# A change to a kernel

A Trainium2 kernel in raw Bass. Each change is traced through the code before it is run; then its result is given, and at the end why.

## The inputs

From the reference program:

~~~python
D_MODEL = 1024
BATCH = 1
SEQ = 512
DEPTH = 1
N_HEADS = 16
HEAD_DIM = 64
N_KV_GROUPS = 4
HEADS_PER_GROUP = N_HEADS // N_KV_GROUPS
CMP_BLOCK = 32
CMP_STRIDE = 16
CMP_HIDDEN = 256
SEL_BLOCK = 64
N_SELECT = 16
WINDOW = 512
NSA_Q_BLOCK = 64
FORCE = 1e4
CONV_DIM = D_MODEL
CONV_WIDTH = 3
N_MEM = 256
MEM_HEADS = 4
MEM_HEAD_DIM = D_MODEL // MEM_HEADS
REL_BUCKETS = 32
REL_MAX_DIST = 128
D_FF = 2816
EPS = 1e-6
NEG = -1e30
NSA_WIDTH = N_HEADS * HEAD_DIM
KV_WIDTH = N_KV_GROUPS * HEAD_DIM
MEM_WIDTH = MEM_HEADS * MEM_HEAD_DIM
IN_SPLITS = (NSA_WIDTH, 6 * KV_WIDTH, 3 * N_HEADS, 3 * CONV_DIM, MEM_WIDTH, 3 * D_MODEL)
IN_WIDTH = NSA_WIDTH + 6 * KV_WIDTH + 3 * N_HEADS + 3 * CONV_DIM + MEM_WIDTH + 3 * D_MODEL
DEPTH_2 = 2
HEAD_DIM_2 = D_MODEL // N_HEADS
HD = N_HEADS * HEAD_DIM_2
D_FF_2 = ((8 * D_MODEL + 3 * 256 - 1) // (3 * 256)) * 256
PLE_DIM = 256
BLOCK_Q = 128
N_A = DEPTH_2 // 2
N_B = DEPTH_2 - N_A
_drawn_inputs = setup_inputs
def setup_inputs(seed=0):
    out = dict(first_inputs(seed))
    for name, value in second_inputs(seed + 1).items():
        if name != "x":
            out[name + "_2"] = value
    return out
def setup_inputs(seed=0):
    import zlib
    import numpy as np
    out = dict(_drawn_inputs(seed))
    spreads = {}
    factors = {'q_norm_g': 8.0,
     'k_norm_g': 8.0,
     'cmp_pe_k': 8.0,
     'cmp_pe_v': 4.69,
     'conv_b': 5.753,
     'mem_norm_g': 8.0,
     'mem_q_norm_g': 8.0,
     'mem_k_norm_g': 8.0,
     'ffn2_norm_g': 3.076,
     'attn_norm_g_2': 3.402,
     'shared_norm_g_2': 4.027,
     'shared_b_f_2': 5.988,
     'shared_k_norm_g_2': 8.0,
     'fox_q_norm_g_2': 8.0,
     'ple_norm_g_2': 46.756,
     'ffn_norm_g_2': 4.469}
    for name, (base, spread) in spreads.items():
        noise = np.random.default_rng([zlib.crc32(name.encode()), seed]).standard_normal(out[name].shape)
        drawn = base * np.exp(spread * noise) if base else spread * noise
        out[name] = __import__('jax').numpy.asarray(drawn.astype(out[name].dtype))
    for name, factor in factors.items():
        out[name] = (out[name] * factor).astype(out[name].dtype)
    return out
~~~

## The kernel

This version passes the check below. Parts that the changes do not touch are left out, as marked.

~~~python
from contextlib import ExitStack
import concourse.bass as bass
import numpy as np
from concourse import mybir
F32 = mybir.dt.float32
F32R = mybir.dt.float32r
ACT = mybir.ActivationFunctionType
ALU = mybir.AluOpType
AX = mybir.AxisListType
P = 128
D = 1024
S = 512
NCH = D // P
NTT = S // P
F = 2816
NF = F // P
NH = 16
# ... lines 18 to 20 left out
NCMP = 31
# ... lines 22 to 52 left out
U0, T0, BLOCKS, PLACE = stream_plan()
UNITS = {name: units for name, units, _ in STREAM}
NU = len(BLOCKS)
# ... lines 56 to 77 left out
def build(nc, w8, w11, x_t, mem_t, p_t, vec_d, con_d, wg_d, wf_d, cw1_d, cw2_d, rel_d, hot_d, aug_d, out_t, stop=99):
    es = ExitStack()
    with es:
        def sb(name, shape, dt=F32, stack=es):
            return stack.enter_context(nc.sbuf_tensor(name, shape, dt))
        sems = {}
        def sem(name):
            if name not in sems:
                sems[name] = es.enter_context(nc.semaphore(name))
            return sems[name]
        x = sb("x", [P, NCH, S])
        a_hi = sb("a_hi", [P, NCH, S], F32R)
        a_lo = sb("a_lo", [P, NCH, S], F32R)
        raw = [sb(f"raw{i}", [P, K11 * P]) for i in range(4)]
        w_hi = [sb(f"w_hi{i}", [P, K11 * P], F32R) for i in range(2)]
        w_lo = [sb(f"w_lo{i}", [P, K11 * P], F32R) for i in range(2)]
        rstd = sb("rstd", [P, S])
# ... lines 95 to 106 stand in the diff
        def cst(name, n=P, p=P):
            return con[0:p, CON[name]:CON[name] + n]
        def vcol(name, k=0, n=1):
            return vec[:, VEC[name] + k:VEC[name] + k + n]
        ident = cst("ident")
        with ExitStack() as ph:
            hot = sb("hot", [33, 1024], F32, ph)
            rel = sb("rel", [33, NH], F32, ph)
            table = sb("table", [NH, 1024], F32, ph)
        with ExitStack() as ph:
            h_hi = sb("h_hi", [P, NF, S], F32R, ph)
            h_lo = sb("h_lo", [P, NF, S], F32R, ph)
        with ExitStack() as ph:
# ... lines 120 to 123 left out
            with ExitStack() as ph2:
# ... lines 125 to 138 left out
                with ExitStack() as ph3:
# ... lines 140 to 143 left out
                    cprob = sb("cprob", [P, 2, NTT, NCMP], F32, ph3)
                    cprob_t = sb("cprob_t", [32, S], F32, ph3)
            with ExitStack() as ph2:
# ... lines 147 to 156 left out
                with ExitStack() as ph3:
                    km = sb("km", [P, NCH, NMEM], F32, ph3)
# ... lines 159 to 161 left out
                with ExitStack() as ph3:
                    b_hi = sb("b_hi", [P, NCH, S], F32R, ph3)
                    b_lo = sb("b_lo", [P, NCH, S], F32R, ph3)
        with ExitStack() as ph:
            q2 = sb("q2", [P, NCH, S], F32, ph)
            k2 = sb("k2", [P, NCH, S], F32, ph)
# ... lines 168 to 174 stand in the diff
            with ExitStack() as ph2:
                augq = [sb(f"augq{i}", [2, 2, S], F32, ph2) for i in range(2)]
                augk = [sb(f"augk{i}", [2, 2, S], F32, ph2) for i in range(2)]
                with ExitStack() as ph3:
                    fprob = [sb(f"fprob{i}", [P, 10 * P], F32, ph3) for i in range(2)]
                    fprob_t = sb("fprob_t", [P, NTT, S], F32, ph3)
                with ExitStack() as ph3:
                    wf_raw = sb("wf_raw", [P, NCH * NH], F32, ph3)
                    wf_hi = sb("wf_hi", [P, NCH * NH], F32R, ph3)
                    wf_lo = sb("wf_lo", [P, NCH * NH], F32R, ph3)
# ... lines 185 to 193 stand in the diff
        fcum_d = nc.dram_tensor("forget_cumsum", [NH, S], F32)
        bank = [es.enter_context(nc.psum_tensor(f"bank{i}", [P, 512], F32)) for i in range(8)]
        block = es.enter_context(nc.Block())
        def loop(eng, a, b, body):
            if b - a >= 2:
                with eng.Fori(a, b) as i:
                    body(i)
            elif b > a:
                body(a)
        def groups(eng, name, per, body, ahead=0, first=0):
# ... lines 204 to 215 left out
        def steady(eng, body, run=None):
# ... lines 217 to 219 left out
        class Link:
# ... lines 221 to 229 left out
            def wait(self, n):
                self.eng.wait_ge(self.sem, self.off + n)
            def loop(self, a, b, per, body, run=None):
                start = self.n
                def counted(i):
                    self.n, self.off = start, (i - a) * per
                    body(i)
                    assert self.n - start == per, (self.n - start, per)
                (run or (lambda f: loop(self.eng, a, b, f)))(counted)
                self.n, self.off = start + (b - a) * per, 0
        last_unit, n_updates = {0: (60, 1), 1: (80, 1), 2: (80, 1), 3: (220, 3), 4: (252, 4), 5: (322, 6),
                               6: (354, 7)}.get(stop, (NU, 9))
        split_base = {}
        q = 0
        for nm, n in SPLITS:
            split_base[nm] = q
            q += n
        tiles = {
# ... lines 248 to 260 left out
            "fox_q": [("norm", q2[:, c, :], negfq[:, 0:1], "mean_head", 1) for c in range(8)],
        }
        norm0, sq0, v0, g, n, v = {}, {}, {}, 0, 0, 0
        for nm in tiles:
            norm0[nm], sq0[nm], v0[nm] = g, n, v
            g += sum(1 / t[4] for t in tiles[nm] if t[0] == "norm")
            n += sum(t[0] == "norm" for t in tiles[nm])
            v += sum(t[0] == "v" for t in tiles[nm])
            g = int(g)
        taken0, n = {}, 4
        for nm, units, nk in STREAM:
# ... lines 272 to 279 stand in the diff
        items = [(0, 0, 512), (1, 0, 384), (2, 0, 256), (1, 384, 128)]
        z_ops = [(0, 0, 512), (1, 512, 512), (2, 1024, 256)]
        z_at = [0, 512, 1024, 896]
        p_at = [0, 128, 384, 768]
        @block.sync
        def _(eng):
# ... lines 286 to 292 left out
            for c in range(0, NCH, 2):
                eng.dma_start(x[:, c:c + 2, :], x_t[:, c:c + 2, :]).then_inc(sem(f"x_in{c // 2}"), 16)
            u = 0
            while u < last_unit:
# ... lines 297 to 304 left out
                    for k in range(4):
                        load(u, i, k)
                loop(eng, 0, its, body)
# ... lines 308 to 316 stand in the diff
            def unit(u, off, dst, hi, lo, nk, start=True, stop=True, kbase=0, w0=0, parts=None):
                s = u % 2
                eng.wait_ge(sem("w_lo_ready"), u + off + 1)
                for b in range(nk):
                    w = slice((w0 + b) * P, (w0 + b + 1) * P)
                    if parts is not None:
                        eng.wait_ge(sem("lo_done"), 2 + parts + b + 1)
                    mm(dst, w_hi[s][:, w], hi[:, kbase + b], start=start and b == 0, stop=False)
                    mm(dst, w_lo[s][:, w], hi[:, kbase + b], start=False, stop=False)
                    last = mm(dst, w_hi[s][:, w], lo[:, kbase + b], start=False, stop=stop and b == nk - 1)
                return last
            def mean(name, n=S, b=4):
                eng.wait_ge(sem("sqsum_done"), mean_no[name] + 1)
                mm(bank[b][:, 0:n], cst("mean_d"), sqsum[:, 0:n], start=True, stop=True)\
                    .then_inc(sem("mean_done"), 1)
            def ffn(f, name):
                mean(f"ffn{f}")
                u, q = U0[f"ffn{f}_in"], split_base[f"ffn{f}"]
                def body(i):
                    for k in range(4):
                        if not isinstance(i, int) or i:
                            eng.wait_ge(sem("tmp_ready"), q + 2 * i + k // 2 - 1)
                        unit(u + k, 4 * i, bank[k][:, :], a_hi, a_lo, K8,
                             parts=split_base[f"ffn{f}_norm"] if k == 0 else None).then_inc(sem("unit_done"), 1)
                groups(eng, f"ffn{f}_in", 4, body, first=1)
                v, xb = U0[f"ffn{f}_out"], x0[f"ffn{f}_out"]
                def body(i):
                    for k in range(4):
                        eng.wait_ge(sem("x_done"), xb + 4 * i + k - 3)
                        unit(v + 2 * k, 8 * i, bank[k][:, :], h_hi, h_lo, K11, stop=False,
                             parts=q if k == 0 else None)\
                            .then_inc(sem("unit_done"), 1)
                        unit(v + 2 * k + 1, 8 * i, bank[k][:, :], h_hi, h_lo, K11, start=False, kbase=K11,
                             parts=q + K11 if k == 0 else None)\
                            .then_inc(sem("unit_done"), 1)
                groups(eng, f"ffn{f}_out", 8, body)
            def project(name, hi, lo, n=S, parts=None, midway=None):
# ... lines 354 to 356 left out
                def post():
                    nonlocal g, vn
                    while pending:
                        kind, t, sq = pending.pop(0)
                        if kind == "norm":
                            size = ts[t][4]
                            eng.wait_ge(sem("tile_taken"), taken0[name] + (ended[-2] + 1 if len(ended) >= 2 else 0))
# ... lines 364 to 370 left out
                        else:
                            eng.wait_ge(sem("tile_taken"), taken0[name] + t + 1)
# ... lines 373 to 380 left out
                for t, tile in enumerate(ts):
                    if t == 4 and midway:
                        midway()
                    eng.wait_ge(sem("tile_taken"), taken0[name] + t - 3)
                    last = unit(u + t, 0, bank[t % 4][:, 0:n], hi, lo, K8, parts=parts if t == 0 else None)
                    last.then_inc(sem("unit_done"), 1)
                    post()
                    if tile[0] == "norm":
# ... lines 389 to 443 left out
                last.then_inc(sem("table_raw"), 1)
# ... lines 445 to 524 left out
                eng.wait_ge(sem("tile_taken"), taken0["memkv"] + 8)
# ... lines 526 to 528 left out
                eng.wait_ge(sem("tile_taken"), taken0["gnsa"])
# ... lines 530 to 566 left out
                        unit(u + k, 4 * i, bank[k][:, :], hi, lo, K8, parts=parts if k == 0 else None).then_inc(sem("unit_done"), 1)
                groups(eng, name, 4, body)
            def stick_breaking():
# ... lines 570 to 606 left out
                eng.wait_ge(sem("tile_taken"), taken0["sb_qkv"] + 24)
                eng.wait_ge(sem("vtok_done"), v0["fox_kv"])
# ... lines 609 to 629 left out
            def forgetting():
                for name in ("f_scored", "f_valued"):
                    eng.sem_inc(sem(name), 1)
# ... lines 633 to 638 left out
                eng.wait_ge(sem("tile_taken"), taken0["fox_q"] + 8)
                scores(0, 0)
                scores(0, 1)
                def body(i, end):
                    for e in range(4):
# ... lines 644 to 651 left out
                            eng.wait_ge(sem("f_out_taken"), 2 * i + b + 1)
                        values(lambda j: vs2[b][:, j, 64 * p:64 * p + 64], fprob_t, 16 * i, e, p, "f_", True, True)
                loop(eng, 0, 3, lambda i: body(i, False))
# ... lines 655 to 669 stand in the diff
            ffn(0, "ffn0")
            if stop < 1:
                return
            eng.wait_ge(sem("const_rest"), 16)
            mean("mix")
            project("qkv0", a_hi, a_lo, parts=split_base["mix_norm"])
# ... lines 676 to 698 left out
            tiles_by_four("sb_o", a_hi, a_lo, "x_done", x0["sb_o"])
# ... lines 700 to 712 left out
            tiles_by_four("fox_o", a_hi, a_lo, "x_done", x0["fox_o"])
# ... lines 714 to 718 left out
        def _(eng):
# ... lines 720 to 724 left out
            def split(v, i, per):
                nk = BLOCKS[v]
                eng.wait_ge(sem(f"w_raw{v % 4}"), 16 * (v // 4 + 1) + i * (per * 4))
                if v >= 2:
                    eng.wait_ge(sem("unit_done"), v - 1 + i * per)
                act(w_hi[v % 2][:, 0:nk * P], raw[v % 4][:, 0:nk * P], ACT.Copy).then_inc(sem("w_hi_ready"), 1)
            def ahead(name, i, k, per):
                v = U0[name] + k + 2
                if isinstance(i, int):
                    v += i * per
                    if v < last_unit:
                        split(v, 0, per)
                else:
                    split(v, i, per)
            def root(name, n=S, b=4):
                log_exp_tables()
                eng.wait_ge(sem("mean_done"), mean_no[name] + 1)
                own(act(rstd[:, 0:n], bank[b][:, 0:n], ACT.Ln, bias=epsc[:, 0:1]))
                act(rstd[:, 0:n], rstd[:, 0:n], ACT.Exp, scale=-0.5).then_inc(sem("rstd_ready"), 1)
            def high_parts(name, hi, n=S, chunks=range(NCH)):
                q = split_base[name]
                for k in chunks:
                    eng.wait_ge(sem("tmp_ready"), q + k + 1)
                    act(hi[:, k, :], tmp[k % 2][:, 0:n], ACT.Copy).then_inc(sem("hi_done"), 1)
            def norm(name, hi, n=S, mean=True):
                if mean:
                    root(name, n)
                high_parts(f"{name}_norm", hi, n)
            def ffn(f):
                norm(f"ffn{f}", a_hi)
                u, q = U0[f"ffn{f}_in"], split_base[f"ffn{f}"]
                def body(i):
                    for k in range(4):
                        ahead(f"ffn{f}_in", i, k, 4)
                        if k % 2 == 0:
                            eng.wait_ge(sem("unit_done"), u + 4 * i + k + 1)
                            eng.wait_ge(sem("tmp_ready"), q + 2 * i + k // 2 - 1)
                            act(act_t[k // 2][:, :], bank[k][:, :], ACT.Silu).then_inc(sem("silu_done"), 1)
                        else:
                            h = 2 * i + k // 2
# ... lines 765 to 770 stand in the diff
                groups(eng, f"ffn{f}_out", 8, body, 2)
            def project(name, n=S, midway=None):
                u, ts, g, vn, sq = U0[name], tiles[name], norm0[name], v0[name], sq0[name]
                pending, ended = [], []
                def post():
                    nonlocal g, vn
                    while pending:
                        kind, t = pending.pop(0)
                        if kind == "norm":
                            eng.wait_ge(sem("head_mean"), g + 1)
                            eng.wait_ge(sem("tile_taken"), taken0[name] + (ended[-2] + 1 if len(ended) >= 2 else 0))
                            ended.append(t)
                            own(act(tmp[g % 2][:, 0:n], bank[4 + g % 2][:, 0:n], ACT.Ln, bias=epsc[:, 0:1]))
                            act(tmp[g % 2][:, 0:n], tmp[g % 2][:, 0:n], ACT.Exp, scale=-0.5).then_inc(sem("root_done"), 1)
# ... lines 785 to 792 left out
                for t, tile in enumerate(ts):
# ... lines 794 to 796 left out
                    if tile[0] == "norm":
                        need = g + sum(kind == "norm" for kind, _ in pending) - (1 if tile[4] == 1 else 0)
                        if need >= 1:
                            eng.wait_ge(sem("head_mean"), need)
                        eng.wait_ge(sem("unit_done"), u + t + 1)
                        act(act_t[sq % 2][:, 0:n], bank[t % 4][:, 0:n], ACT.Square).then_inc(sem("square_ready"), 1)
                        sq += 1
                    post()
                    if tile[0] == "norm" and (sq - sq0[name]) % tile[4] == 0:
# ... lines 806 to 809 left out
            def exps(pb, i4, n, pre, slot):
                for i in range(4):
                    eng.wait_ge(sem(pre + "biased"), i4 + 4 * n + i + 1 + 4)
                    w = (i + 1) * P
                    act(pb[:, p_at[i]:p_at[i] + w], pb[:, p_at[i]:p_at[i] + w], ACT.Exp, scale=-1.0,
                        bias=stat[:, 4 * slot + i:4 * slot + i + 1],
                        accum_out=stat[:, 8 + 4 * slot + i:9 + 4 * slot + i]).then_inc(sem(pre + "exped"), 1)
# ... lines 817 to 823 left out
            def nsa():
                def cexp(c, par):
                    eng.wait_ge(sem("n_cmin"), 2 * c + par + 1)
                    act(cprob[:, par], cprob[:, par], ACT.Exp, scale=-1.0).then_inc(sem("n_cexped"), 1)
                def ccopy(c, par):
                    eng.wait_ge(sem("n_cturned"), 2 * c + par + 1)
                    eng.wait_ge(sem("n_cvalued"), 2 * c + par + 1)
                    act(cprob_t[0:NCMP, :], bank[6][0:NCMP, :], ACT.Copy).then_inc(sem("n_ccopied"), 1)
# ... lines 832 to 846 left out
            def mem_attention():
# ... lines 848 to 853 left out
                def copy(t):
                    eng.wait_ge(sem("m_turned"), t + 1)
                    if t >= 4:
                        eng.wait_ge(sem("m_valued"), t // 4)
                    i = t % 4
                    act(mprob_t[:, :, i * P:(i + 1) * P], bank[6 + t % 2][:, 0:NMEM].rearrange("p (k n) -> p k n", n=P),
                        ACT.Copy).then_inc(sem("m_copied"), 1)
# ... lines 861 to 866 left out
            def gate_tiles(name, count, base, high=None):
                u = U0[name]
                def high_part(i, k):
                    eng.wait_ge(sem("tmp_ready"), base + 4 * i + k + 1)
                    act(col(high, 4 * i + k), tmp[k % 2][:, :], ACT.Copy).then_inc(sem("hi_done"), 1)
                def body(i):
                    for k in range(4):
                        ahead(name, i, k, 4)
                        eng.wait_ge(sem("unit_done"), u + 4 * i + k + 1)
                        eng.wait_ge(sem(count), base + 4 * i + k - 1)
                        act(act_t[k % 2][:, :], bank[k][:, :], ACT.Sigmoid).then_inc(sem("sigmoid_done"), 1)
# ... lines 878 to 882 left out
            def conv():
                u = U0["conv"]
                def body(i):
                    for k in range(4):
                        ahead("conv", i, k, 4)
                        if k == 0:
                            eng.wait_ge(sem("unit_done"), u + 4 * i + 1)
                            eng.wait_ge(sem("tile_taken"), taken0["conv"] + 4 * i)
                            act(cb[:, :], bank[0][:, :], ACT.Copy).then_inc(sem("gates_copied"), 1)
                        if k == 1:
                            eng.wait_ge(sem("unit_done"), u + 4 * i + 2)
                            act(act_t[0][:, :], bank[1][:, :], ACT.Copy).then_inc(sem("gates_copied"), 1)
                        if k == 3:
                            eng.wait_ge(sem("unit_done"), u + 4 * i + 4)
                            act(act_t[1][:, :], bank[3][:, :], ACT.Sigmoid).then_inc(sem("sigmoid_conv"), 1)
                groups(eng, "conv", 4, body, 2)
            def stick_breaking():
# ... lines 900 to 915 left out
                def out(c):
                    eng.wait_ge(sem("s_valued"), 2 * c + 3)
                    act(col(a_hi, c), bank[6][:, :], ACT.Copy).then_inc(sem("s_out_hi"), 1)
# ... lines 919 to 932 left out
            def forgetting():
                exps(fprob[0], 0, 0, "f_", 0)
                exps(fprob[1], 0, 1, "f_", 1)
                def body(i, end):
                    for e in range(4):
# ... lines 938 to 942 left out
                        if e % 2:
                            c = 2 * i + e // 2
                            eng.wait_ge(sem("f_valued"), 2 * c + 3)
                            act(col(a_hi, c), bank[7][:, :], ACT.Copy).then_inc(sem("f_out_hi"), 1)
                loop(eng, 0, 3, lambda i: body(i, False))
# ... lines 948 to 962 stand in the diff
            eng.wait_ge(sem("table_stored"), 16)
            ffn(0)
            eng.wait_ge(sem("const_in"), 16)
            eng.wait_ge(sem("const_rest"), 16)
            act(mask_r[:, :], cst("below"), ACT.Copy).then_inc(sem("masks"), 1)
            act(ident_r[:, :], ident, ACT.Copy).then_inc(sem("masks"), 1)
            if stop < 1:
                return
            norm("mix", a_hi)
            project("qkv0")
            eng.wait_ge(sem("wg_in"), 16)
            act(wg_hi[:, :], wg_raw[:, :], ACT.Copy).then_inc(sem("wg_hi_done"), 1)
# ... lines 975 to 977 left out
            for kv in range(2):
# ... lines 979 to 984 left out
                if kv == 0:
                    eng.wait_ge(sem("kcmp_raw"), 1)
                    act(csq[:, 0, :], bank[6][:, 0:2 * NCMP], ACT.Square).then_inc(sem("ksq_ready"), 1)
# ... lines 988 to 990 left out
                else:
                    eng.wait_ge(sem("vcmp_raw"), 1)
                    act(vcmp[0:NCMP, :], bank[6][0:NCMP, 0:256], ACT.Copy).then_inc(sem("vcmp_done"), 1)
# ... lines 994 to 998 left out
            def mem_norm(half):
# ... lines 1000 to 1002 left out
                eng.wait_ge(sem("lo_done"), 2 + split_base["mem_norm"] + 4 * half + 4)
# ... lines 1004 to 1008 left out
            eng.wait_ge(sem("tile_taken"), taken0["gmem"])
# ... lines 1010 to 1017 left out
            groups(eng, "sb_o", 4, lambda i: [ahead("sb_o", i, k, 4) for k in range(4)], 2)
# ... lines 1019 to 1027 left out
            act(wf_hi[:, :], wf_raw[:, :], ACT.Copy).then_inc(sem("wf_hi_done"), 1)
# ... lines 1029 to 1035 left out
            groups(eng, "fox_o", 4, lambda i: [ahead("fox_o", i, k, 4) for k in range(4)], 2)
# ... lines 1037 to 1041 left out
        def _(eng):
            own = Link(eng, "vector_step")
            def wait(name, n):
                eng.wait_ge(sem(name), n)
            def square(c, first=False):
                if first:
                    own(eng.tensor_tensor(sqsum[:, :], x[:, c, :], x[:, c, :], ALU.mult))
                else:
                    own(eng.tensor_tensor(sqtmp[:, :], col(x, c), col(x, c), ALU.mult))
                    own(eng.tensor_tensor(sqsum[:, :], sqsum[:, :], sqtmp[:, :], ALU.add))
# ... lines 1052 to 1055 left out
            def normalize(name, src, gain, hi, lo, n, used, mean=True, b=4, chunks=range(NCH)):
                q = split_base[f"{name}_norm"]
                if mean:
                    wait("rstd_ready", mean_no[name] + 1)
                    refine(rstd[:, 0:n], bank[b][:, 0:n], sqtmp[:, 0:n])
                if used:
                    wait("unit_done", used)
                def rest(k):
                    wait("hi_done", q + k + 1)
                    eng.tensor_tensor(lo[:, k, :], tmp[k % 2][:, 0:n], hi[:, k, :].bitcast(F32), ALU.subtract)\
                        .then_inc(sem("lo_done"), 1)
                for k in chunks:
                    wait("lo_done", q + k + 1)
                    eng.scalar_tensor_tensor(out=tmp[k % 2][:, 0:n], in0=src[:, k, :], scalar=vcol(gain, k),
                                             in1=rstd[:, 0:n], op0=ALU.mult, op1=ALU.mult)\
                        .then_inc(sem("tmp_ready"), 1)
                    if k > chunks[0]:
                        rest(k - 1)
                rest(chunks[-1])
            def update(name, factor, per=4):
                u, xb = U0[name], x0[name]
                two = UNITS[name] // NCH
                own(eng.memset(sqsum[:, :], 0.0))
                def body(i):
                    for k in range(4):
                        wait("unit_done", u + 4 * two * i + two * (k + 1))
                        eng.scalar_tensor_tensor(out=col(x, 4 * i + k), in0=bank[k][:, :], scalar=factor,
                                                 in1=col(x, 4 * i + k), op0=ALU.mult, op1=ALU.add)\
                            .then_inc(sem("x_done"), 1)
                        wait("x_done", xb + 4 * i + k + 1)
                        square(4 * i + k)
                own.loop(0, 2, 8, body)
                eng.sem_inc(sem("sqsum_done"), 1)
            def ffn(f, used):
                normalize(f"ffn{f}", x, f"ffn{f}", a_hi, a_lo, S, used)
                u, q = U0[f"ffn{f}_in"], split_base[f"ffn{f}"]
                def body(i):
                    for j in range(2):
                        h = 2 * i + j
                        wait("silu_done", NF * f + h + 1)
                        wait("unit_done", u + 4 * i + 2 * j + 2)
                        wait("lo_done", q + h + 1)
                        eng.tensor_tensor(tmp[j][:, :], act_t[j][:, :], bank[2 * j + 1][:, :], ALU.mult)\
                            .then_inc(sem("tmp_ready"), 1)
                        wait("hi_done", q + h + 1)
# ... lines 1101 to 1106 stand in the diff
                group = []
                scratch = sqtmp if name in ("fox_kv", "qmem") else rstd
                def taken(ins):
                    ins.then_inc(sem("tile_taken"), 1)
                for t, tile in enumerate(ts):
                    if t in (3, 5) and midway:
                        wait("tile_taken", taken0[name] + t - 1)
                        midway(t // 2 - 1)
                    b = bank[t % 4]
                    if tile[0] == "norm":
# ... lines 1117 to 1127 left out
                    wait("unit_done", u + t + 1)
# ... lines 1129 to 1135 left out
                    else:
# ... lines 1137 to 1142 left out
                        wait("tile_taken", taken0[name] + t + 1)
            def small_rest(lo, full, hi, ready, done):
                wait(ready, 1)
                eng.tensor_tensor(lo[:, :], full[:, :], hi[:, :].bitcast(F32), ALU.subtract).then_inc(sem(done), 1)
            def bias(pb, terms, i4, n, pre, slot):
                for i in range(4):
                    wait(pre + "scored", i4 + 4 * n + i + 2)
                    eng.sem_inc(sem(pre + "scores_seen"), 1)
# ... lines 1151 to 1164 left out
            def nsa():
# ... lines 1166 to 1168 left out
                def cmp_bias(c, par):
                    cs, mn = cprob[:, par], stat[:, 32 + 4 * par:36 + 4 * par]
                    wait(f"n_strips{par}", 16 * c + 16)
                    wait("n_cscored", 2 * c + par + 1)
                    for i in range(NTT):
                        at = 415 - P * i
                        last = eng.tensor_tensor(cs[:, i, :], bank[6][:, i * 32:i * 32 + NCMP],
                                                 strip[:, par, at:at + 16 * NCMP - 15:16], ALU.add)
                    last.then_inc(sem("n_cadded"), 1)
                    wait("n_cadded", 2 * c + par + 2)
                    own(eng.tensor_reduce(mn, cs, AX.X, ALU.min))
                    for i in range(NTT):
                        last = eng.tensor_scalar(cs[:, i, :], cs[:, i, :], stat[:, 32 + 4 * par + i:33 + 4 * par + i],
# ... lines 1182 to 1195 stand in the diff
                    par, h = n // 2, 8 * a + 4 * (n // 2) + r
                    bias(prob[n % 2], strip[:, par, :], 16 * c, n, "n_", n % 2)
                    if out is not None:
# ... lines 1199 to 1201 left out
                def ahead(c, r, a, n, out=None):
                    cmp_bias(c, n)
                    item(c, r, a, n, out)
                    cmp_scale(c, 8 * a + 4 * n + r, n)
# ... lines 1206 to 1242 left out
            def gnsa():
                tk = taken0["gnsa"]
                def body(i):
                    for k in range(4):
                        wait("sigmoid_done", gates0["gnsa"] + 4 * i + k + 1)
                        eng.tensor_tensor(col(mixed, 4 * i + k), col(mixed, 4 * i + k), act_t[k % 2][:, :], ALU.mult)\
                            .then_inc(sem("tile_taken"), 1)
                loop(eng, 0, 2, body)
                wait("tile_taken", tk + 8)
            def conv():
                u, tk = U0["conv"], taken0["conv"]
                own(eng.memset(cu[:, 0:2], 0.0))
                def body(i):
# ... lines 1256 to 1258 left out
                    wait("unit_done", u + 4 * i + 3)
                    eng.tensor_tensor(cu[:, 2:S + 2], act_t[0][:, :], bank[2][:, :], ALU.mult).then_inc(sem("tile_taken"), 3)
                    wait("tile_taken", tk + 4 * i + 3)
# ... lines 1262 to 1268 left out
                    eng.tensor_tensor(cy[:, :], cy[:, :], act_t[1][:, :], ALU.mult).then_inc(sem("tile_taken"), 1)
                    wait("tile_taken", tk + 4 * i + 4)
                    own(eng.tensor_tensor(col(mixed, i), col(mixed, i), cy[:, :], ALU.add))
                own.loop(0, 8, 5, body)
            def gmem():
                q, tk = split_base["gmem"], taken0["gmem"]
                def body(i):
                    for k in range(4):
                        c = 4 * i + k
                        wait("sigmoid_done", gates0["gmem"] + c + 1)
                        eng.tensor_tensor(act_t[k % 2][:, :], act_t[k % 2][:, :], col(om, c), ALU.mult)\
                            .then_inc(sem("tile_taken"), 1)
                        wait("tile_taken", tk + c + 1)
                        wait("lo_done", q + c + 1)
                        eng.tensor_tensor(tmp[k % 2][:, :], col(mixed, c), act_t[k % 2][:, :], ALU.add)\
                            .then_inc(sem("tmp_ready"), 1)
# ... lines 1285 to 1316 left out
            def forgetting():
# ... lines 1318 to 1322 left out
                def body(i, end):
                    for e in range(4):
# ... lines 1325 to 1328 left out
                        if e % 2:
                            c = 2 * i + e // 2
                            wait("f_out_hi", c + 1)
                            eng.tensor_tensor(col(a_lo, c), bank[7][:, :], col(a_hi, c).bitcast(F32), ALU.subtract)\
                                .then_inc(sem("f_out_taken"), 1)
                own.loop(0, 3, 4, lambda i: body(i, False))
# ... lines 1335 to 1349 stand in the diff
                        c = 4 * i + k
# ... lines 1351 to 1377 stand in the diff
            wait("const_rest", 16)
            normalize("mix", x, "mix", a_hi, a_lo, S, U0["qkv0"])
            project("qkv0")
# ... lines 1381 to 1405 left out
            eng.sem_inc(sem("sqsum_done"), 1)
# ... lines 1407 to 1431 left out
            eng.tensor_tensor(fl[:, 0, :], bank[7][:, 0:NTT * NH], vcol("bf", 0, 64), ALU.add).then_inc(sem("f_biasadded"), 1)
            wait("f_softplus", 1)
            eng.scalar_tensor_tensor(out=fl[:, 1, :], in0=fl[:, 0, :], scalar=0.0, in1=fl[:, 2, :], op0=ALU.min,
                                     op1=ALU.subtract).then_inc(sem("log_f"), 1)
            normalize("attn1", x, "attn1", a_hi, a_lo, S, U0["fox_q"], mean=False)
            wait("fcum_raw", 1)
            eng.tensor_copy(fcum[:, :], bank[7][0:NH, :]).then_inc(sem("fcum_ready"), 1)
# ... lines 1439 to 1446 left out
        def _(eng):
            def rest(v, i):
                nk = BLOCKS[v]
                eng.wait_ge(sem("w_hi_ready"), v + 4 * i + 1)
                eng.tensor_tensor(w_lo[v % 2][:, 0:nk * P], raw[v % 4][:, 0:nk * P],
                                  w_hi[v % 2][:, 0:nk * P].bitcast(F32), ALU.subtract).then_inc(sem("w_lo_ready"), 1)
            def rests(a, b):
                b = min(b, last_unit)
                while a < b:
                    n = 1
                    while a + n < b and BLOCKS[a + n] == BLOCKS[a]:
                        n += 1
                    def body(i, a=a):
                        for k in range(4):
                            rest(a + k, i)
                    loop(eng, 0, n // 4, body)
                    for v in range(a + n // 4 * 4, a + n):
                        rest(v, 0)
                    a += n
            eng.dma_start(rel[:, :], rel_d).then_inc(sem("rel_in"), 16)
            eng.dma_start(hot[:, :], hot_d).then_inc(sem("rel_in"), 16)
            eng.wait_ge(sem("table_ready"), 2)
# ... lines 1469 to 1478 left out
            eng.wait_ge(sem("unit_done"), U0["qkv0"])
# ... lines 1480 to 1535 left out
            eng.wait_ge(sem("tile_taken"), taken0["sb_qkv"] + 10)
            qk(0, 0)
            qk(0, 1)
            rests(U0["sb_qkv"] + 14, U0["sb_qkv"] + 22)
# ... lines 1540 to 1542 left out
            rests(U0["sb_qkv"] + 22, U0["sb_o"] + 2)
            eng.wait_ge(sem("tile_taken"), taken0["sb_qkv"] + 24)
            eng.wait_ge(sem("vtok_done"), v0["fox_kv"])
            loop(eng, 1, 4, body)
# ... lines 1547 to 1556 stand in the diff
            eng.dma_start(wf_raw[:, :], wf_d).then_inc(sem("wf_in"), 16)
            for b in range(2):
                eng.dma_start(augq[b][1:2, :, :], aug_d[0:1]).then_inc(sem(f"f_aug{b}"), 16)
                eng.dma_start(augk[b][0:1, :, :], aug_d[1:2]).then_inc(sem(f"f_aug{b}"), 16)
            rests(U0["fox_kv"] + 2, U0["fox_q"] + 2)
# ... lines 1562 to 1566 left out
            eng.wait_ge(sem("vtok_done"), v0["fox_kv"] + 2)
# ... lines 1568 to 1571 left out
            rests(U0["fox_q"] + 2, U0["fox_q"] + 6)
# ... lines 1573 to 1575 left out
            eng.wait_ge(sem("tile_taken"), taken0["fox_q"] + 1)
            qk(0, 0)
            rests(U0["fox_q"] + 6, U0["fox_o"] + 2)
            eng.wait_ge(sem("tile_taken"), taken0["fox_q"] + 8)
# ... lines 1580 to 1591 stand in the diff
    def put(name, v):
        con[:, CON[name]:CON[name] + v.shape[1]] = v
    put("ident", np.eye(P))
# ... lines 1595 to 1613 left out
def kernel(**inputs):
# ... lines 1615 to 1626 left out
    def proj(w):
# ... lines 1628 to 1681 left out
    out = nc.dram_tensor("out_t", (P, NCH, S), F32, kind="ExternalOutput").ap()
# ... lines 1683 to 1687 left out
~~~

## The check

Each version is built for the chip and then run in the instruction-level simulator with its race detector on. The run must end, and the outputs must be finite and agree with the reference within bounds. A version can fail by a data race, a semaphore race, a deadlock, NaN or inf, wrong values, a read of memory that it has not written, or a refusal by the build. The simulator fills memory that was never written with NaN and refuses most reads of bytes that still belong to an earlier tile.

## Change 1, to the kernel above

~~~diff
--- before.py
+++ after.py
@@ -95,12 +95,19 @@
         sqsum = sb("sqsum", [P, S])
         sqtmp = sb("sqtmp", [P, S])
         tmp = [sb(f"tmp{i}", [P, S]) for i in range(2)]
-        act_t = [sb(f"act_t{i}", [P, S]) for i in range(2)]
+        with ExitStack() as ph:
+            act_t = [sb(f"act_t{i}", [P, S], F32, ph) for i in range(2)]
+        with ExitStack() as ph:
+            p_raw = sb("p_raw", [P, 2, S], F32, ph)
+        p_lo = sb("p_lo", [P, 2, S], F32R)
+        with ExitStack() as ph:
+            vs2 = [sb(f"vs2{i}", [P, NTT, P], F32, ph) for i in range(2)]
+        p_hi = sb("p_hi", [P, 2, S], F32R)
         vec = sb("vec", [P, NVEC])
         con = sb("con", [P, NCON])
         vt = [sqtmp, sqsum]
         epsc = sb("epsc", [P, 1])
-        stat = sb("stat", [P, 96])
+        stat = sb("stat", [P, 48])
         negq, negfq, negmq = sb("negq", [P, 1]), sb("negfq", [P, 1]), sb("negmq", [P, 2])
         mask_r = sb("mask_r", [P, P], F32R)
         ident_r = sb("ident_r", [P, P], F32R)
@@ -168,7 +175,6 @@
             v2 = sb("v2", [P, NTT, D], F32, ph)
             qs2 = [sb("qs2", [P, S], F32, ph), act_t[0]]
             ks2 = [sb("ks2", [P, S], F32, ph), act_t[1]]
-            vs2 = [sb(f"vs2{i}", [P, NTT, P], F32, ph) for i in range(2)]
             with ExitStack() as ph2:
                 sp = [sb(f"sp{i}", [P, 10 * P], F32, ph2) for i in range(2)]
                 wt = [sb(f"wt{i}", [P, 10 * P], F32, ph2) for i in range(2)]
@@ -185,9 +191,6 @@
                     fl = sb("fl", [P, 3, NTT * NH], F32, ph3)
                     fcum = sb("fcum", [NH, S], F32, ph3)
         with ExitStack() as ph:
-            p_raw = sb("p_raw", [P, 2, S], F32, ph)
-            p_hi = sb("p_hi", [P, 2, S], F32R, ph)
-            p_lo = sb("p_lo", [P, 2, S], F32R, ph)
             proj = sb("proj", [P, NCH, S], F32, ph)
         table_d = nc.dram_tensor("bias_table", [NH, 1024], F32)
         rows_d = nc.dram_tensor("bias_rows", [NH, P * 1024], F32)
@@ -272,8 +275,6 @@
             taken0[nm] = n
             if nm in tiles or nm in ("gnsa", "conv", "gmem"):
                 n += units
-            if nm.endswith("_proj"):
-                n += 8
         gates0 = {"gnsa": 0, "gmem": 8, "ple0_gate": 16, "ple1_gate": 24}
         x0 = {nm: 4 + 8 * n for n, nm in enumerate(UPDATES)}
         mean_no = {nm: n for n, nm in enumerate(MEANS)}
@@ -308,9 +309,10 @@
                 for v in range(u + head + 4 * its, u + n):
                     load(v, 0, 0)
                 u += n
-            eng.wait_ge(sem("x_done"), 4 + 8 * n_updates)
-            eng.dma_start(out_t, x[:, :, :]).then_inc(sem("out_stored"), 16)
-            eng.wait_ge(sem("out_stored"), 16)
+            for c in range(0, NCH, 2):
+                eng.wait_ge(sem("x_done"), 4 + 8 * (n_updates - 1) + c + 2)
+                eng.dma_start(out_t[:, c:c + 2, :], x[:, c:c + 2, :]).then_inc(sem("out_stored"), 16)
+            eng.wait_ge(sem("out_stored"), 16 * 4)
         @block.tensor
         def _(eng):
             mm = eng.matmul
@@ -655,15 +657,15 @@
                 body(3, True)
             def ple(n):
                 name = f"ple{n}"
-                mean(name)
                 u = U0[name + "_proj"]
                 eng.wait_ge(sem("p_split"), n + 1)
                 for t in range(8):
-                    eng.wait_ge(sem("tile_taken"), taken0[name + "_proj"] + t - 3)
-                    last = unit(u + t // 4, 0, bank[t % 4][:, :], p_hi, p_lo, 2, w0=2 * (t % 4))
-                    if t % 4 == 3:
-                        last.then_inc(sem("unit_done"), 1)
-                eng.wait_ge(sem("tile_taken"), taken0[name + "_proj"] + 8)
+                    if t == 4:
+                        mean(name, b=0)
+                    if t >= 4:
+                        eng.wait_ge(sem("proj_copied"), 8 * n + t - 3)
+                    last = unit(u + t // 4, 0, bank[4 + t % 4][:, :], p_hi, p_lo, 2, w0=2 * (t % 4))
+                    last.then_inc(sem("unit_done" if t % 4 == 3 else "proj_done"), 1)
                 tiles_by_four(name + "_gate", a_hi, a_lo, "x_done", x0[name + "_gate"], split_base[name + "_norm"])
             bias_table()
             eng.wait_ge(sem("const_in"), 16)
@@ -765,6 +767,9 @@
                             eng.wait_ge(sem("tmp_ready"), q + h + 1)
                             act(col(h_hi, h), tmp[k // 2][:, :], ACT.Copy).then_inc(sem("hi_done"), 1)
                 groups(eng, f"ffn{f}_in", 4, body, 2)
+                if f >= 2:
+                    eng.wait_ge(sem("p_in"), 16 * (f - 2) + 16)
+                    act(p_hi[:, :, :], p_raw[:, :, :], ACT.Copy).then_inc(sem("p_hi_done"), 1)
                 def body(i):
                     for k in range(8):
                         ahead(f"ffn{f}_out", i, k, 8)
@@ -948,15 +953,30 @@
                 body(3, True)
             def ple(n):
                 name = f"ple{n}"
-                eng.wait_ge(sem("p_in"), 16 * n + 16)
-                act(p_hi[:, :, :], p_raw[:, :, :], ACT.Copy).then_inc(sem("p_hi_done"), 1)
-                norm(name, a_hi)
-                for k in range(2):
-                    ahead(name + "_proj", 0, k, 4)
+                def copy(t):
+                    if t % 4 == 3:
+                        eng.wait_ge(sem("unit_done"), U0[name + "_proj"] + t // 4 + 1)
+                    else:
+                        eng.wait_ge(sem("proj_done"), 6 * n + 3 * (t // 4) + t % 4 + 1)
+                    act(proj[:, t, :], bank[4 + t % 4][:, :], ACT.Copy).then_inc(sem("proj_copied"), 1)
+                for t in range(4):
+                    copy(t)
+                ahead(name + "_proj", 0, 0, 4)
+                root(name, b=0)
+                for t in range(4, 8):
+                    copy(t)
+                ahead(name + "_proj", 0, 1, 4)
+                high_parts(name + "_norm", a_hi)
                 gate_tiles(name + "_gate", "x_done", x0[name + "_gate"])
             eng.dma_start(vec[:, :], vec_d).then_inc(sem("vec_in"), 16)
             eng.dma_start(con[:, 0:2 * P], con_d[:, 0:2 * P]).then_inc(sem("const_in"), 16)
             eng.dma_start(con[:, 2 * P:], con_d[:, 2 * P:]).then_inc(sem("const_rest"), 16)
+            for c in range(1, NCH, 2):
+                eng.wait_ge(sem(f"x_in{c // 2}"), 16)
+                act((act_t[0], act_t[1], tmp[0], tmp[1])[c // 2][:, :], x[:, c, :], ACT.Square).then_inc(sem("odd_squares"), 1)
+            eng.wait_ge(sem("table_raw"), 1)
+            for h in range(2):
+                act(table[:, h * 512:(h + 1) * 512], bank[6 + h][0:NH, :], ACT.Copy).then_inc(sem("table_ready"), 1)
             eng.wait_ge(sem("eps_set"), 1)
             split(0, 0, 4)
             split(1, 0, 4)
@@ -1101,6 +1121,10 @@
                         eng.tensor_tensor(col(h_lo, h), tmp[j][:, :], col(h_hi, h).bitcast(F32), ALU.subtract)\
                             .then_inc(sem("lo_done"), 1)
                 loop(eng, 0, NF // 2, body)
+                if f >= 2:
+                    wait("p_hi_done", f - 1)
+                    eng.tensor_tensor(p_lo[:, :, :], p_raw[:, :, :], p_hi[:, :, :].bitcast(F32), ALU.subtract)\
+                        .then_inc(sem("p_split"), 1)
                 update(f"ffn{f}_out", 0.5 if f < 2 else 1.0)
             def project(name, n=S, midway=None):
                 u, ts, g, vn = U0[name], tiles[name], norm0[name], v0[name]
@@ -1182,14 +1206,14 @@
                                                  None, ALU.subtract)
                     last.then_inc(sem("n_cmin"), 1)
                 def cmp_scale(c, h, par):
-                    cs, sm = cprob[:, par], stat[:, 48 + 4 * par:52 + 4 * par]
+                    cs, sm = cprob[:, par], stat[:, 40 + 4 * par:44 + 4 * par]
                     wait("n_cexped", 2 * c + par + 1)
                     own(eng.tensor_reduce(sm, cs, AX.X, ALU.add))
                     own(eng.reciprocal(sm, sm))
                     own(eng.tensor_tensor(sm, sm, gate(h, 0), ALU.mult))
                     own(eng.tensor_tensor(sm, sm, vcol("anyv", 0, 4), ALU.mult))
                     for i in range(NTT):
-                        last = eng.tensor_scalar(cs[:, i, :], cs[:, i, :], stat[:, 48 + 4 * par + i:49 + 4 * par + i],
+                        last = eng.tensor_scalar(cs[:, i, :], cs[:, i, :], stat[:, 40 + 4 * par + i:41 + 4 * par + i],
                                                  None, ALU.mult)
                     last.then_inc(sem("n_cscaled"), 1)
                 def item(c, r, a, n, out=None):
@@ -1335,15 +1359,9 @@
                 body(3, True)
             def ple(n, used):
                 name = f"ple{n}"
-                wait("p_hi_done", n + 1)
-                eng.tensor_tensor(p_lo[:, :, :], p_raw[:, :, :], p_hi[:, :, :].bitcast(F32), ALU.subtract)\
-                    .then_inc(sem("p_split"), 1)
-                normalize(name, x, name, a_hi, a_lo, S, used)
-                u, xb = U0[name + "_proj"], x0[name + "_gate"]
-                for t in range(8):
-                    wait("unit_done", u + t // 4 + 1)
-                    eng.tensor_copy(proj[:, t, :], bank[t % 4][:, :]).then_inc(sem("tile_taken"), 1)
-                wait("tile_taken", taken0[name + "_proj"] + 8)
+                normalize(name, x, name, a_hi, a_lo, S, used, b=0)
+                xb = x0[name + "_gate"]
+                wait("proj_copied", 8 * n + 8)
                 own(eng.memset(sqsum[:, :], 0.0))
                 def body(i):
                     for k in range(4):
@@ -1351,27 +1369,29 @@
                         wait("sigmoid_done", gates0[name + "_gate"] + c + 1)
                         own(eng.tensor_tensor(act_t[k % 2][:, :], act_t[k % 2][:, :], col(proj, c), ALU.mult))
                         eng.tensor_tensor(col(x, c), col(x, c), act_t[k % 2][:, :], ALU.add).then_inc(sem("x_done"), 1)
-                        wait("x_done", xb + c + 1)
-                        square(c)
-                own.loop(0, 2, 12, body)
-                eng.sem_inc(sem("sqsum_done"), 1)
+                        if n == 0:
+                            wait("x_done", xb + c + 1)
+                            square(c)
+                own.loop(0, 2, 12 if n == 0 else 4, body)
+                if n == 0:
+                    eng.sem_inc(sem("sqsum_done"), 1)
             for name, n in (("x_done", 4), ("tile_taken", 4), ("lo_done", 2), ("n_biased", 4), ("f_biased", 4),
                             ("n_copied", 2), ("f_copied", 2), ("n_cadded", 1), ("n_out_taken", 1), ("s_exped", 2),
                             ("s_out_taken", 1), ("f_out_taken", 1)):
                 eng.sem_inc(sem(name), n)
             eng.memset(epsc[:, :], EPS).then_inc(sem("eps_set"), 1)
-            wait("table_raw", 1)
-            for h in range(2):
-                eng.tensor_copy(table[:, h * 512:(h + 1) * 512], bank[6 + h][0:NH, :]).then_inc(sem("table_ready"), 1)
+            for c in range(NCH):
+                if c % 2 == 0:
+                    wait(f"x_in{c // 2}", 16)
+                    square(c, c == 0)
+                else:
+                    wait("odd_squares", c // 2 + 1)
+                    own(eng.tensor_tensor(sqsum[:, :], sqsum[:, :], (act_t[0], act_t[1], tmp[0], tmp[1])[c // 2][:, :], ALU.add))
+            eng.sem_inc(sem("sqsum_done"), 1)
             wait("vec_in", 16)
             own(eng.tensor_scalar(negq[:, :], vcol("qn"), -HD ** -0.5, None, ALU.mult))
             own(eng.tensor_scalar(negfq[:, :], vcol("fq"), -HD ** -0.5, None, ALU.mult))
             own(eng.tensor_scalar(negmq[:, :], vcol("mq", 0, 2), -256 ** -0.5, None, ALU.mult))
-            for c in range(NCH):
-                if c % 2 == 0:
-                    wait(f"x_in{c // 2}", 16)
-                square(c, c == 0)
-            eng.sem_inc(sem("sqsum_done"), 1)
             ffn(0, 0)
             if stop < 1:
                 return
@@ -1547,10 +1567,10 @@
             if stop < 5:
                 rests(U0["sb_o"] + 2, last_unit)
                 return
-            rests(U0["sb_o"] + 2, U0["ple0_proj"] + 2)
-            eng.wait_ge(sem("unit_done"), U0["ple0_proj"])
+            rests(U0["sb_o"] + 2, U0["ffn2_out"])
+            eng.wait_ge(sem("tmp_ready"), split_base["ffn2"] + NF)
             eng.dma_start(p_raw[:, :, :], p_t[0]).then_inc(sem("p_in"), 16)
-            rests(U0["ple0_proj"] + 2, U0["fox_kv"] + 2)
+            rests(U0["ffn2_out"], U0["fox_kv"] + 2)
             if stop < 6:
                 return
             eng.wait_ge(sem("x_done"), x0["ple0_gate"] + 8)
@@ -1580,12 +1600,12 @@
             qk(0, 1)
             eng.wait_ge(sem("vtok_done"), v0["fox_q"])
             loop(eng, 1, 4, body)
-            rests(U0["fox_o"] + 2, U0["ple1_proj"] + 2)
+            rests(U0["fox_o"] + 2, U0["ffn3_out"])
             if stop < 7:
                 return
-            eng.wait_ge(sem("unit_done"), U0["ple1_proj"])
+            eng.wait_ge(sem("tmp_ready"), split_base["ffn3"] + NF)
             eng.dma_start(p_raw[:, :, :], p_t[1]).then_inc(sem("p_in"), 16)
-            rests(U0["ple1_proj"] + 2, NU)
+            rests(U0["ffn3_out"], NU)
 def constants():
     con = np.zeros((P, NCON), np.float32)
     r, c = np.arange(P)[:, None], np.arange(P)[None, :]
~~~

### Trace

**Step 1. The diff, hunk by hunk.**
- Allocation: `act_t`, `p_raw` and `vs2` go into stacks that close at once; `p_lo` and `p_hi` become lasting; `stat` shrinks from 96 to 48 columns.
- `vs2` leaves the fox phase. `p_raw/p_hi/p_lo` leave the phase of `proj`.
- `taken0` drops the 8 counts for each `_proj`.
- sync: four output DMAs, each behind its own `x_done` count.
- PE `ple`: banks 4..7, mean into bank 0, semaphores `proj_done` and `proj_copied`.
- ACT `ffn`: makes `p_hi` for f >= 2. ACT `ple`: copies `proj`, `root(b=0)`, then high parts.
- ACT start: odd squares into `act_t` and `tmp`, and the table copy from banks 6 and 7.
- DVE `ffn`: makes `p_lo`. `cmp_scale` moves to columns 40..47. DVE `ple`: no copies, no squares when n is 1. DVE start: even squares plus sums.
- Pool: the `p_raw` DMA moves to the end of ffn2_in and ffn3_in.

**Step 2. What shares bytes?**
`act_t` takes 2 x 2048 = 4096 bytes and is released. `p_raw` [P,2,512] takes 4096 bytes there and is released. `p_lo` then keeps that place. `vs2` takes 2 x 4 x 128 x 4 = 4096 bytes, and `p_hi` keeps its place. So `act_t`, `p_raw` and `p_lo` plausibly share one region, and `vs2` and `p_hi` another. This is also how the kernel's phases share memory. Each crossing needs an order.

**Step 3. Does the `p_raw` DMA overwrite a live `act_t`?**
Pool waits `tmp_ready >= split_base["ffn2"] + NF`. In DVE `ffn`, product h increments `tmp_ready` after reading `act_t[j]`, and ACT's high part for h waits `q + h + 1`. So q + 22 means that h = 21 has read `act_t`, and each Silu was awaited through `silu_done`. After that, ffn_out uses only `sqtmp` and `sqsum` in `update`, and weight splits in ACT. The next printed writer of `act_t` is the Sigmoid in `gate_tiles`. The DMA overwrites nothing live.

**Step 4. `p_lo` over `p_raw`.**
ACT waits `p_in` (f=2: 16; f=3: 32), copies to `p_hi` and increments `p_hi_done`. DVE waits `p_hi_done >= f - 1` (1, then 2) and subtracts. ACT's read of `p_raw` is therefore finished. The subtraction overwrites its own first input at identical addresses, 4 bytes per element. `tensor_tensor` has no 2-port mode, by the Trainium skill's VectorE page, so the half-split overlap hazard does not arise. PE waits `p_split >= n + 1`.

**Step 5. Is `p_lo` destroyed before PE has read it?**
The first Sigmoid into `act_t` follows `copy(7)` on ACT, which waits `unit_done >= U0 + 2`. The last projection matmul gives that increment, and the Trainium skill's TensorE page has matmuls completing in program order. The reads precede the write.

**Step 6. `p_hi` against `vs2`.**
For n=0 the sb attention's reads of `vs2` precede sb_o, ffn2_in and the `p_hi` copy. The fox phase follows `x_done >= x0["ple0_gate"] + 8` on Pool, after the projection read `p_hi`. The `vs2` writers are in omitted lines, but Pool's printed wait stands ahead of the fox part. For n=1, fox_o consumes the attention outputs before ffn3. No crossing is left open in the printed lines.

**Step 7. Can the new wait in ACT `ffn` deadlock?**
ACT stops at `p_in` with ffn2_out units 0 and 1 already split. Pool has done `rests(..., U0["ffn2_out"])`, exactly the low parts that PE needs to finish ffn2_in. The last split waits `unit_done >= U0["ffn2_out"]`, which those permit. DVE's h = 21 needs Silu and unit results, all produced. Then Pool issues the DMA and resumes at `U0["ffn2_out"]`; nothing in the DMA waits on ACT. DVE waits for `p_hi_done` before `update`, while PE has every `lo_done` it needs. There is no cycle.

**Step 8. PE and ACT in `ple`, by hand.**
t=0,1,2 increment `proj_done` to 6n+1..6n+3; t=3 increments `unit_done` to U0+1. ACT copies t=0..3 on those values, raising `proj_copied` to 8n+4. PE at t=4 computes the mean, then waits 8n+1 and writes bank 4; t=5 waits 8n+2; t=7 waits 8n+4. ACT for t=4 waits 6n+4, for t=6 waits 6n+6, for t=7 waits U0+2. Each n gives six `proj_done` and eight `proj_copied`, so n=1 starts at 6 and 8 as coded.

ACT splits gate unit 0 after `unit_done >= U0 + 1`, and gate unit 1 after U0 + 2: the old slot rule. `root` waits for the mean, which PE reaches without needing `root`. No cycle appears.

**Step 9. Banks.**
Is bank 0 free for the mean? `mean` waits `sqsum_done`, which follows all of `update`'s reads of banks 0..3. DVE's `refine` reads bank 0 before any `lo_done` of the normalization, and the first gate matmul waits `lo_done` through `parts`. Banks 4..7 are rewritten only behind `proj_copied`; the next users after the gates follow `hi_done`, which ACT gives after its copies. Before ple0, banks 4..7 held attention results, consumed before sb_o. No two engines meet in a bank.

**Step 10. `proj` over `h_hi`.**
`proj` now starts the phase region, where `h_hi` lies. Its first copy waits for a projection matmul, later in PE order than every ffn_out matmul, so `h_hi` is dead. DVE reads `proj` only after `proj_copied >= 8n + 8`. In the fox phase the place is `q2`, filled after ple0's gates. The move is covered.

**Step 11. Counts on DVE.**
For n=0 each k has one `own` plus two in `square`: 12 per trip. For n=1 it is 4. Both match `own.loop`. `tile_taken` lost its eight increments together with the eight in `taken0`. The absent last `sqsum_done` has no printed waiter after ple1. `normalize` waits `rstd_ready`, so PE has read `sqsum` before the memset.

**Step 12. The start.**
ACT writes `act_t[0]`, `act_t[1]`, `tmp[0]`, `tmp[1]` for c=1,3,5,7, each after its `x_in`. DVE adds them after `odd_squares` 1..4, with `own` between steps; `sqsum` starts at c=0 by a write. Reuse of `tmp` is behind DVE's own adds, and Silu is behind the mean. ACT's const DMAs are issued before it blocks, and `table_raw` rests on Pool's `rel` and `hot` loads. ACT gives `table_ready` twice; Pool waits for 2. `table_stored` still guards `h_hi`.

**Step 13. Output DMAs.**
With n_updates 9 the base is 4 + 64 = 68, which is x0 of the last update. Chunk pair 0 waits 70, the last pair 76. Increments are in DVE order, and no square reads `x` afterwards. All four complete at 64.

**Step 14. `stat` and space.**
Printed columns: 0..15 for `exps`, 32..39 minima, 40..47 sums; all lie below 48. Uses in omitted lines cannot be checked. Non-fox phases grow by 4096 - 192 = 3904 bytes, while the fox phase loses 192. With h_hi/h_lo the named large buffers reach 202,752 bytes including `p_hi`, but NVEC, NCON and other phases are not shown, so no total can be formed. The shrink of `stat` suggests that the space was fitted.

**Step 15. Weighing.**
No fault was found. The riskiest new access is the `p_raw` DMA over `act_t`, closed by `eng.wait_ge(sem("tmp_ready"), split_base["ffn2"] + NF)`. The remaining doubts are the unseen space total and unseen `stat` columns. The forecast is that the version will pass.

Verdict before the run: it passes the check (chance of passing: 83 in 100).

### Result

The version passed the check.

## Why change 1 passed

A near version failed with a semaphore race:

~~~text
SemaphoreRace: PE (I-6374) increments semaphore 117:unit_done from 312 to 313 and is not ordered after Activation (I-10643)'s wait for it >= 312, which can be met by PE (I-6342) (incremented it to 312) and also by this update: on hardware the wait may pass after either.
~~~

From that version to this one:

~~~diff
--- before.py
+++ after.py
@@ -666,7 +666,5 @@
                         eng.wait_ge(sem("proj_copied"), 8 * n + t - 3)
                     last = unit(u + t // 4, 0, bank[4 + t % 4][:, :], p_hi, p_lo, 2, w0=2 * (t % 4))
-                    last.then_inc(sem("proj_done"), 1)
-                    if t % 4 == 3:
-                        eng.sem_inc(sem("unit_done"), 1)
+                    last.then_inc(sem("unit_done" if t % 4 == 3 else "proj_done"), 1)
                 tiles_by_four(name + "_gate", a_hi, a_lo, "x_done", x0[name + "_gate"], split_base[name + "_norm"])
             bias_table()
@@ -957,5 +955,8 @@
                 name = f"ple{n}"
                 def copy(t):
-                    eng.wait_ge(sem("proj_done"), 8 * n + t + 1)
+                    if t % 4 == 3:
+                        eng.wait_ge(sem("unit_done"), U0[name + "_proj"] + t // 4 + 1)
+                    else:
+                        eng.wait_ge(sem("proj_done"), 6 * n + 3 * (t // 4) + t % 4 + 1)
                     act(proj[:, t, :], bank[4 + t % 4][:, :], ACT.Copy).then_inc(sem("proj_copied"), 1)
                 for t in range(4):
~~~

The weakest place is the `unit_done` count at the projection. ffn2 ends at 312 units (252 at stop 4, plus 44 and 16). ACT's `split` for unit 313 waits `v - 1`, which is 312, likely the wait in the message. It vouches that the last ffn2_out matmul has finished.

PE can run t=0..3 without that split: they need only unit 312's weights and `p_split`, and the mean comes at t=4. So nothing holds the 313th increment behind ACT's wait. What keeps it right is `last.then_inc(sem("unit_done" if t % 4 == 3 else "proj_done"), 1)`: the increment rides on a matmul. The Trainium skill's TensorE page has matmuls completing in program order, so 312 is always reached first by the last ffn2_out matmul.

The near version used `eng.sem_inc(sem("unit_done"), 1)`. By the skill's PSUM page, a sequencer-only increment waits only for dispatch of earlier work, so it could supply the count in place of the earlier matmul. The message says so: the wait "can be met by PE (I-6342)" and "also by this update". ACT's `copy` follows, waiting on 6 `proj_done` and 2 `unit_done` counts per call of `ple`.

On a chip. No chip run of this version is shown, and a pass in the simulator leaves that open.

The trace in hindsight. The forecast was right. Step 8 decided it: its counts recount correctly, 6 `proj_done`, 2 `unit_done` and 8 `proj_copied` per call. But it never asked which increments can meet ACT's earlier wait for 312; the completion order that settles this is quoted only in Step 5, for another buffer.

Step 14 is false in "Non-fox phases grow by 4096 - 192 = 3904 bytes": the phase of `proj` also loses `p_raw`, `p_hi` and `p_lo`, 12,288 bytes, so it falls by 8,384.

Step 9 is false in "Before ple0, banks 4..7 held attention results": PE's `ffn` calls `mean(f"ffn{f}")`, which writes bank 4 by default, so bank 4 last held the mean of ffn2. Its readers, ACT's `root` and DVE's `refine`, come before the `lo_done` that the first ffn2_in matmul awaits, so the conclusion about the banks stands.

Step 2 guessed at address sharing; Steps 6 and 14 rested partly on omitted lines. The pass settles that the build found space and that the checker met no fault in the unseen `stat` columns or `vs2` writers.

To carry over. When a matmul's semaphore increment is moved or split between two counts, check that it stays attached to the matmul, or that a separate `sem_inc` is ordered after each earlier wait on that count or after the increments that the wait counted, and list which increments can meet each earlier wait on that count.
